# A change to a kernel

A Trainium2 kernel in raw Bass. Each change is traced through the code before it is run; then its result is given, and at the end why.

## The inputs

From the reference program:

~~~python
D_MODEL = 1024
BATCH = 1
SEQ = 256
DEPTH = 2
N_MIXERS = 2
N_HEADS = 4
QK_DIM = D_MODEL // (2 * N_HEADS)
V_DIM = D_MODEL // N_HEADS
CHUNK = 128
GATE_CAP = 15.0
CONV_WIDTH = 3
D_FF = 4 * D_MODEL
EPS = 1e-6
N_MLSTM_LAYERS = (DEPTH + 1) // 2
N_CONV_LAYERS = DEPTH // 2
QK_COLS = N_HEADS * QK_DIM
MLSTM_IN = 2 * QK_COLS + 2 * D_MODEL + 2 * N_HEADS
CONV_IN = 3 * D_MODEL
DEPTH_2 = 1
N_MEM = 256
D_MIX = D_MODEL
RET_WIDTH = D_MIX // 2
RET_HEADS = 4
RET_HEAD_DIM = RET_WIDTH // RET_HEADS
POOL_WIDTH = D_MIX - RET_WIDTH
POOL_WINDOWS = (2, 4, 8, 16)
POOL_GROUP = POOL_WIDTH // len(POOL_WINDOWS)
IN_COLS = 4 * RET_WIDTH + POOL_WIDTH
ROPE_BASE = 10000.0
XA_HEADS = 4
XA_HEAD_DIM = D_MODEL // XA_HEADS
D_FF_2 = ((8 * D_MODEL // 3 + 255) // 256) * 256
_drawn_inputs = setup_inputs
def setup_inputs(seed=0):
    out = dict(first_inputs(seed))
    for name, value in second_inputs(seed + 1).items():
        if name != "x":
            out[name + "_2"] = value
    return out
def setup_inputs(seed=0):
    import zlib
    import numpy as np
    out = dict(_drawn_inputs(seed))
    spreads = {}
    factors = {'mix_norm_g_2': 8.0,
     'ret_gn_g_2': 8.0,
     'pool_scale_2': 3.168,
     'xa_norm_g_2': 8.0,
     'mem_norm_g_2': 8.0,
     'ffn_norm_g_2': 8.0,
     'ffn_conv_b_2': 39.329}
    for name, (base, spread) in spreads.items():
        noise = np.random.default_rng([zlib.crc32(name.encode()), seed]).standard_normal(out[name].shape)
        drawn = base * np.exp(spread * noise) if base else spread * noise
        out[name] = __import__('jax').numpy.asarray(drawn.astype(out[name].dtype))
    for name, factor in factors.items():
        out[name] = (out[name] * factor).astype(out[name].dtype)
    return out
~~~

## The kernel

This version passes the check below. Parts that the changes do not touch are left out, as marked.

~~~python
import math
from contextlib import ExitStack
import numpy as np
import concourse.bass as bass
from concourse import mybir
P = 128
T = 256
TT = T // P
D = 1024
C = D // P
F1 = 4 * D
F2 = ((8 * D // 3 + 255) // 256) * 256
NH = 4
# ... lines 14 to 17 left out
XH = D // NH
# ... lines 19 to 23 left out
SLAB = 16 * P
HALF = SLAB // 2
RAW = 4
HL = 2
# ... lines 28 to 53 left out
NPAR = _c
FT = 2 * F2 // P
FC = F2 // P
NORMS = ["pre", "pre", "post", "pre", "post", "pre", "post", "pre", "post", "pre", "pre", "pre", "last"]
def build(nc, xT, memT, pos, weights, wgate, params, poolw, tri, mask, select, decay, freq, recount, out):
    f32, f32r, i32 = mybir.dt.float32, mybir.dt.float32r, mybir.dt.int32
    ALU, ACT, AX = mybir.AluOpType, mybir.ActivationFunctionType, mybir.AxisListType
    ctx = ExitStack()
    with ctx:
        place = [nc.sbuf_base + (-nc.sbuf_base) % 64]
        def sb(name, shape, dt, at=None):
            size = int(np.prod(shape[1:])) * 4
            if at is None:
                off = place[0]
                place[0] += (size + 31) // 32 * 32
            else:
                off = at[0]
                at[0] += (size + 31) // 32 * 32
            return nc.alloc_sbuf_tensor_at(name, list(shape), dt, offset=off)
# ... lines 73 to 79 stand in the diff
        memL = sb("memL", [P, C, T], f32r)
        memk = sb("memk", [P, C, T], f32)
# ... lines 82 to 98 stand in the diff
        squares = sb("squares", [P, 4, 2, T], f32, at)
        sq = [squares[:, i, :, :] for i in range(4)]
        end = at[0]
        at = [scratch]
        hrelu = [sb(f"hrelu{i}", [P, 2, T], f32, at) for i in range(2)]
        hsq = [sb(f"hsq{i}", [P, 2, T], f32, at) for i in range(2)]
        at = [scratch + C * T * 4]
        ang = sb("ang", [P, T], f32, at)
        turn = sb("turn", [P, T], f32, at)
        part = sb("part", [P, T], f32, at)
        at = [scratch]
        mem = sb("mem", [P, C, T], f32, at)
        at = [scratch]
# ... lines 112 to 117 left out
        at = [region]
# ... lines 119 to 126 left out
        at = [region]
# ... lines 128 to 166 left out
        at = [mixer]
# ... lines 168 to 174 left out
        at = [mixer]
# ... lines 176 to 183 left out
        ro = sb("ro", [P, NH, T], f32, at)
        rosq = sb("rosq", [P, NH, T], f32, at)
        at2 = [at[0]]
        rms8 = sb("rms8", [P, NH, TT], f32, at2)
        rr8 = sb("rr8", [P, NH, TT], f32, at2)
        poolwt = sb("poolwt", [P, NH, P], f32, at2)
        recountt = sb("recountt", [P, NH, 16], f32, at2)
        PADW = 16
        upl = [sb(f"upl{i}", [P, 2, PADW + T], f32, at2) for i in range(2)]
        sl = [sb(f"sl{i}", [P, PADW + T], f32, at2) for i in range(2)]
        assert at2[0] <= hidden_end, at2
        pooled, yret = ropc, rops
# ... lines 196 to 202 stand in the diff
        xp = [sb(f"xp{i}", [P, TT, T], f32, at) for i in range(2)]
        xpn = [sb(f"xpn{i}", [P, TT, T], f32, at) for i in range(2)]
        xpT = [sb(f"xpT{i}", [P, TT, T], f32, at) for i in range(2)]
        xmax = sb("xmax", [P, NH, TT], f32, at)
        xneg = sb("xneg", [P, NH, TT], f32, at)
        xsum = sb("xsum", [P, NH, TT], f32, at)
        xrec = sb("xrec", [P, NH, TT], f32, at)
        assert place[0] <= nc.sbuf_usable_end, (place, nc.sbuf_usable_end)
        po = [ctx.enter_context(nc.psum_tensor(f"po{i}", [P, 2, 512], f32)) for i in range(2)]
        pn = ctx.enter_context(nc.psum_tensor("pn", [P, 512], f32))
        pa = ctx.enter_context(nc.psum_tensor("pa", [P, 512], f32))
        pb = ctx.enter_context(nc.psum_tensor("pb", [P, 512], f32))
        pc = ctx.enter_context(nc.psum_tensor("pc", [P, 512], f32))
        bank_of = (pb, pc, pn, pa)
        s_raw = [sem(f"raw_loaded{i}") for i in range(RAW)]
        s_hi, s_lo = sem("weights_hi"), sem("weights_lo")
        s_slab = sem("slab_done")
        s_half = sem("first_half_done")
        s_first = sem("first_half_loaded")
        s_group = sem("glu_group_done")
        s_drain = {"A": sem("drained_act"), "V": sem("drained_dve")}
        s_par, s_cst, s_mem = sem("params_loaded"), sem("ident_and_wgates_loaded"), sem("memory_loaded")
        s_x = [sem(f"x_loaded{i}") for i in range(4)]
        s_set, s_causal = sem("constants_set"), sem("masks_loaded")
# ... lines 227 to 233 stand in the diff
        s_mixH, s_mix = sem("mix_hi"), sem("mix_ready")
        s_hs, s_hidH, s_hid = sem("hidden_squared"), sem("hidden_hi"), sem("hidden_ready")
        s_wgs, s_gates, s_gz, s_gt, s_gcap, s_sp = [sem("gates_" + n) for n in (
            "weights_gained", "multiplied", "biased", "tanh", "capped", "softplus")]
        s_cum, s_av, s_avT, s_mrow, s_mT, s_md, s_em = [sem("m_" + n) for n in (
            "log_sums", "a", "a_turned", "row_maxima", "maxima_turned", "minus_m", "exp_minus_m")]
        s_osig = sem("output_gate_sigmoid")
        s_S, s_darg, s_dexp, s_P, s_num, s_numk = [sem("head_" + n) for n in (
            "scores", "exponents", "decays", "probabilities", "numerator", "numerator_kept")]
        s_hms, s_hr, s_hn, s_hT, s_mixf = [sem("head_" + n) for n in ("mean_sq", "r", "normed", "turned", "gated")]
        s_u, s_cv, s_cf = [sem("conv_" + n) for n in ("input", "last_tap", "output")]
        s_pos, s_rc = sem("positions_loaded"), sem("retention_consts_loaded")
# ... lines 246 to 253 stand in the diff
        s_fc, s_fcd, s_fs, s_fh, s_fH, s_f = [sem("glu_" + n) for n in (
            "last_tap", "other_taps", "silu", "product", "hi", "ready")]
        s_gained = sem("output_gained")
        s_outv, s_outp, s_out = sem("output_ready_dve"), sem("output_ready_pool"), sem("output_stored")
        def col(name, i=0, n=1):
            return par[:, PCOL[name] + i:PCOL[name] + i + n]
        def over_pair(ap):
            return ap.rearrange("p (a t) -> p a t", a=1).to_broadcast([P, 2, T])
        def slot(g):
            return po[g % 2]
        def kept_before(norm):
            pre = sum(k == "pre" for k in NORMS[:norm])
# ... lines 266 to 279 left out
        def _(sp):
            sp.dma_start(x[:, 0:2, :], xT[:, 0:2, :]).then_inc(s_x[0], 16)
            sp.dma_start(par[:, :], params).then_inc(s_par, 16)
# ... lines 283 to 288 left out
            for dst, src in [(ident[:, :], tri[1, :, :]), (wg[:, :, :], wgate)]:
                sp.dma_start(dst, src).then_inc(s_cst, 16)
# ... lines 291 to 320 left out
        def _(pe):
# ... lines 322 to 327 left out
            def products(psum, n, w, k, aH, aL, ac, start, stop):
                wc = slice(k * 256 + n * P, k * 256 + (n + 1) * P)
                pe.matmul(psum[:, n, 0:T], wH[w][:, wc], aH[:, ac, :], start=start, stop=False)
                pe.matmul(psum[:, n, 0:T], wH[w][:, wc], aL[:, ac, :], start=False, stop=False)
                return pe.matmul(psum[:, n, 0:T], wL[w][:, wc], aH[:, ac, :], start=False, stop=stop)
            def slab(s, w, psum, aH, aL, c0=0, first=True, last=True, ready=None, between={}):
                for k in range(8):
# ... lines 335 to 338 left out
                    for n in range(2):
                        mm = products(psum, n, w, k, aH, aL, c0 + k, first and k == 0, last and k == 7)
                    if k == 3:
                        mm.then_inc(s_half, 1)
                    if k in between:
                        between[k]()
                mm.then_inc(s_slab, 1)
            def slab_by_token(s, w, psum, aH, aL, between={}):
                for k in range(8):
# ... lines 348 to 350 left out
                    for t in range(TT):
                        tc = slice(t * P, t * P + P)
                        pe.matmul(psum[:, t, 0:256], aH[:, k, tc], wH[w][:, wc], start=k == 0, stop=False)
                        pe.matmul(psum[:, t, 0:256], aL[:, k, tc], wH[w][:, wc], start=False, stop=False)
                        mm = pe.matmul(psum[:, t, 0:256], aH[:, k, tc], wL[w][:, wc], start=False, stop=k == 7)
                    if k == 3:
                        mm.then_inc(s_half, 1)
                    if k in between:
                        between[k]()
                mm.then_inc(s_slab, 1)
            def phase_slab(name, i, aH, aL, by_token=False, ready=None, between={}):
                s, g = SLAB0[name] + i, GROUP0[name] + i
                slot_free(g)
                if by_token:
                    slab_by_token(s, s % HL, slot(g), aH, aL, between)
                else:
                    slab(s, s % HL, slot(g), aH, aL, ready=ready, between=between)
            def fill(n, between={}):
                if n == 4:
                    pe.wait_ge(s_mm, 4)
                phase_slab(f"f{n}", 0, memH, memL, by_token=n >= 4, between=between)
            def norm_sums(n):
                if n:
                    pre, other = kept_before(n)
                    if NORMS[n - 1] == "pre":
                        pe.wait_ge(s_Rs, pre)
                    else:
                        pe.wait_ge(s_t, 4 * other)
                if n == 1:
                    pe.wait_ge(s_darg, NH)
                pe.wait_ge(s_sqa, squares_added(n + 1))
                pe.wait_ge(s_sq, 4 * n + 4)
                for t in range(TT):
                    tc = slice(t * P, t * P + P)
                    squared = [sq[0][:, 0, tc]]
                    if NORMS[n] != "pre":
                        squared += [sq[3][:, 0, tc], sq[3][:, 1, tc]]
                    for k, chunk in enumerate(squared):
# ... lines 389 to 397 stand in the diff
            def scores(h):
                bank, row = (pc, pn) if h % 2 else (pa, pb)
                if h == 1:
                    pe.wait_ge(s_md, 1)
                if h >= 2:
                    pe.wait_ge(s_P, h - 1)
                    pe.wait_ge(s_darg, h - 1)
                pe.matmul(bank[:, 0:T], kT[:, h, 0:P], qT[:, h, :], start=True, stop=True)
                pe.matmul(bank[:, T:T + P], kT[:, h, P:T], qT[:, h, P:T], start=True, stop=True)
                pe.matmul(row[:, 0:T], selt[:, h, :], mrow[0][:, P:P + T], start=True, stop=True).then_inc(s_S, 1)
            def numerator(h):
# ... lines 409 to 418 left out
            def turn_head(h):
# ... lines 420 to 424 left out
                for e in range(2):
                    for t in range(TT):
                        mm = pe.transpose(pn[:, e * T + t * P:e * T + t * P + P],
                                          hn[h % 2][:, t, e * P:(e + 1) * P], ident[:, :])
                mm.then_inc(s_hT, 1)
            def gates(t, chunks):
                pe.wait_ge(s_wgs, 1)
                for k in chunks:
                    mm = pe.matmul(pa[:, t * 8:t * 8 + 8], x[:, k, t * P:(t + 1) * P], wgs[:, k, :], start=k == 0, stop=k == C - 1)
                if t == TT - 1 and k == C - 1:
                    mm.then_inc(s_gates, 1)
            def log_sums():
# ... lines 437 to 441 left out
                pe.matmul(pa[:, NH:2 * NH], ones[:, :], softp[:, 0, :], start=False, stop=True).then_inc(s_cum, 1)
            def turn_a():
                pe.wait_ge(s_av, 1)
                for t in range(TT):
                    mm = pe.transpose(pb[0:NH, t * P:(t + 1) * P], av[:, t, :], ident[:, :])
                mm.then_inc(s_avT, 1)
            def turn_maxima():
                pe.wait_ge(s_mrow, 1)
                pe.wait_ge(s_Rs, 1)
                for t in range(TT):
                    mm = pe.transpose(pn[:, t * NH:(t + 1) * NH], mrow[0][:, P + t * P:P + (t + 1) * P], ident[0:NH, 0:NH])
                mm.then_inc(s_mT, 1)
# ... lines 454 to 458 left out
            for _ in range(14):
                pe.matmul(pn[:, 0:P], ones[:, :], ones[:, :], start=True, stop=True)
            phase_slab("qk", 0, xnH, xnL, ready=(s_xn, 0))
            phase_slab("qk", 1, xnH, xnL, between=norm(0) | {6: lambda: gates(0, range(4)), 7: lambda: gates(0, range(4, 8))})
            phase_slab("qk", 2, xnH, xnL, between={0: lambda: gates(1, range(4)), 1: lambda: gates(1, range(4, 8))})
            phase_slab("qk", 3, xnH, xnL, between={6: log_sums})
            phase_slab("v", 0, xnH, xnL, by_token=True, between={1: turn_a})
            phase_slab("v", 1, xnH, xnL, by_token=True, between={2: first_scores, 3: turn_maxima, 7: lambda: scores(1)})
            phase_slab("v", 2, xnH, xnL, by_token=True, between={4: lambda: scores(2)})
            phase_slab("v", 3, xnH, xnL, by_token=True, between={1: lambda: scores(3)})
            phase_slab("o", 0, xnH, xnL, between={0: lambda: numerator(0), 1: lambda: norm_sums(1), 5: lambda: norm_spread(1),
                                                  6: lambda: numerator(1)})
            phase_slab("o", 1, xnH, xnL, between={1: lambda: turn_head(0), 2: lambda: numerator(2), 6: lambda: turn_head(1),
                                                  7: lambda: numerator(3)})
# ... lines 473 to 479 stand in the diff
                for i in range(4):
                    phase_slab(name, i, mixH, mixL, ready=(s_mix, mix0) if i == 0 else None, between=between if i == 0 else {})
                fillers(names, n_norm)
            def mlp(layer, feed, n_norm, names):
                up, down = f"up{layer}", f"down{layer}"
                s0, g0 = SLAB0[up], GROUP0[up]
                d0 = DRAIN[g0][1]
                for j in range(4):
                    phase_slab(up, j, xnH, xnL, ready=(s_xn, 4 * feed) if j == 0 else None,
                               between=norm(n_norm) if j == 1 else {})
                with pe.Fori(0, 3) as i:
                    for j in range(4):
                        pe.wait_ge(s_drain["V"], i * 4 + (d0 + 4 + j - 2))
                        slab(i * 4 + (s0 + 4 + j), (s0 + j) % HL, slot(g0 + j), xnH, xnL)
                s0, g0 = SLAB0[down], GROUP0[down]
                d0 = DRAIN[g0][1]
                with pe.Fori(0, 2) as i:
                    for j in range(2):
                        slot_free(g0 + j)
                        pe.wait_ge(s_drain["A"], i * 2 + (d0 + j - 2))
                        for kk in range(4):
                            b = s0 + 4 * j + kk
                            slab(i * 8 + b, b % HL, slot(g0 + j), hH, hL, c0=8 * kk, first=kk == 0, last=kk == 3,
                                 ready=(s_hid, 16 * layer + 4 * kk) if j == 0 else None)
                fillers(names, n_norm + 1)
# ... lines 505 to 510 left out
            def ret_scores(h):
# ... lines 512 to 514 left out
                bank = pc if h % 2 else pa
                pe.matmul(bank[:, 0:T], rk[:, h, 0:P], rq[:, h, :], start=True, stop=True)
                pe.matmul(bank[:, T:T + P], rk[:, h, P:T], rq[:, h, P:T], start=True, stop=True).then_inc(s_rS, 1)
            def ret_values(h):
# ... lines 519 to 526 left out
                bank = bank_of[h]
                pe.matmul(bank[:, 0:T], rv[:, 0, h * RH:(h + 1) * RH], rs[h][:, 0:T], start=True, stop=False)
                pe.matmul(bank[:, P:T], rv[:, 1, h * RH:(h + 1) * RH], rs[h][:, T:T + P], start=False, stop=True)\
                    .then_inc(s_rO, 1)
            def pool_product(j):
                pe.wait_ge(s_pool, j + 1)
                pe.wait_ge(s_rc, 48)
                if j:
                    pe.wait_ge(s_ro, 1)
                else:
                    pe.wait_ge(s_rs, 3)
                for e in range(2):
                    mm = pe.matmul((pb if j else pa)[:, e * T:(e + 1) * T], poolwt[:, 2 * j + e, :], pooled[:, e, :], start=True, stop=True)
                mm.then_inc(s_pw, 1)
            def head_squares():
                pe.wait_ge(s_ro, NH)
                for h in range(NH):
                    for t in range(TT):
                        mm = pe.matmul(pn[:, h * TT + t:h * TT + t + 1], rosq[:, h, t * P:(t + 1) * P], ones[:, 0:1],
# ... lines 546 to 555 stand in the diff
            phase_slab("ru", 0, xnH, xnL)
            phase_slab("ru", 1, xnH, xnL, between={4: lambda: ret_scores(0), 6: lambda: ret_scores(1)})
            phase_slab("rv", 0, xnH, xnL, by_token=True, between={1: lambda: ret_scores(2), 4: lambda: ret_scores(3)})
            phase_slab("rv", 1, xnH, xnL, by_token=True, between={5: lambda: pool_product(0)})
            phase_slab("rg", 0, xnH, xnL, between={2: lambda: ret_values(0), 3: lambda: ret_values(1), 4: lambda: ret_values(2),
                                                   5: lambda: ret_values(3)})
            phase_slab("rg", 1, xnH, xnL, between={0: lambda: pool_product(1), 1: head_squares, 5: lambda: head_spread(0),
                                                   6: lambda: (head_spread(1), head_spread(2)), 7: lambda: head_spread(3)})
            for i in range(4):
                phase_slab("out2", i, mixH, mixL, ready=(s_mix, 8) if i == 0 else None)
            def xa_scores(h):
                pe.wait_ge(s_drain["V"], DRAIN[GROUP0["wq"] + h][1])
                bank = pn if h % 2 else pa
# ... lines 569 to 574 left out
                for t in range(TT):
                    for c in range(2):
                        mm = pe.matmul(bank[:, t * T:(t + 1) * T], xq[h % 2][:, c, t * P:(t + 1) * P], memk[:, 2 * h + c, :],
                                       start=c == 0, stop=c == 1)
                mm.then_inc(s_xs, 1)
            def xa_turn(h):
# ... lines 581 to 583 left out
                for m in range(TT):
                    for t in range(TT):
                        mm = pe.transpose(pb[:, m * T + t * P:m * T + (t + 1) * P], xpn[h % 2][:, t, m * P:(m + 1) * P],
                                          ident[:, :])
                mm.then_inc(s_xT, 1)
            def xa_values(h):
# ... lines 590 to 593 left out
                for c in range(2):
                    for m in range(TT):
                        mm = pe.matmul(pc[:, c * T:(c + 1) * T], memv[:, m, h * XH + c * P:h * XH + (c + 1) * P],
                                       xpT[h % 2][:, m, :], start=m == 0, stop=m == 1)
                mm.then_inc(s_xo, 1)
# ... lines 599 to 603 left out
            fill(7, {1: lambda: xa_scores(3), 2: lambda: xa_values(1), 4: lambda: xa_turn(2), 6: lambda: xa_values(2)})
# ... lines 605 to 611 left out
            with pe.Fori(0, (FT // 2 - 2) // 4) as i:
                for j in range(4):
                    pe.wait_ge(s_drain["V"], i * 4 + (d0 + j))
                    slab(i * 4 + (s0 + 2 + j), (s0 + j) % HL, slot(g0 + j), xnH, xnL)
            s0, g0 = SLAB0["fdown"], GROUP0["fdown"]
            for g in range(4):
                slot_free(g0 + g)
                for k in range(FC):
                    for n in range(2):
# ... lines 621 to 626 left out
                        mm = products(slot(g0 + g), n, s % HL, at_ // 2, hH, hL, k, k == 0, k == FC - 1)
                        if at_ == 7:
                            mm.then_inc(s_half, 1)
                        elif at_ == 15:
                            mm.then_inc(s_slab, 1)
                        elif k == FC - 1 and n == 1:
                            mm.then_inc(s_group, 1)
            norm_sums(12)
            norm_spread(12)
        @block.scalar
        def _(act):
            def split(b, i=None, turns=0, halves=(0, 1)):
                if i is None and b >= SLABS:
                    return
                loaded = 16 * (b // RAW + 1)
                for half in halves:
                    if b == 0 and half == 0:
                        act.wait_ge(s_first, 16)
                    else:
                        act.wait_ge(s_raw[b % RAW], loaded if i is None else i * (16 * turns // RAW) + loaded)
                    if b >= HL:
                        act.wait_ge((s_half, s_slab)[half], b - 1 if i is None else i * turns + (b - 1))
                    hs = slice(half * HALF, (half + 1) * HALF)
                    act.activation(wH[b % HL][:, hs], raw[b % RAW][:, hs], ACT.Copy).then_inc(s_hi, 1)
# ... lines 651 to 664 left out
            def mem_pair(p):
                act.wait_ge(s_mem, 16)
                act.wait_ge(s_sum, 1)
# ... lines 668 to 670 left out
            def keep_R(n, dst):
                act.wait_ge(s_R, n + 1)
                act.activation(dst, pn[:, 128:128 + T], ACT.Copy).then_inc(s_Rs, 1)
# ... lines 674 to 676 left out
            def keep_values(name, i, dst, r, norm_done):
                psum = group(name, i)
                act.wait_ge(s_r, norm_done)
# ... lines 680 to 682 left out
            def keep_y(psum, g, gain):
                act.activation(squares[:, g, :, :], psum[:, :, 0:T], ACT.Square).then_inc(s_sq, 1)
                for e in range(2):
                    if isinstance(g, int):
                        dst, by = y[:, 2 * g + e, :], col(gain, 2 * g + e)
                    else:
                        dst, by = y[:, bass.ts(g * 2 + e, 1), :], par[:, bass.ts(g * 2 + (PCOL[gain] + e), 1)]
# ... lines 690 to 695 left out
            act.activation(warm[:, :], ones[:, 0:1], ACT.Square)
# ... lines 697 to 717 left out
            def keep_vx(h):
                keep_values("v", h, lambda t: vx[:, t, h, 0:VD], rtok, 1)
# ... lines 720 to 726 left out
            def keep_numerator(h):
# ... lines 728 to 732 left out
                for t, bank in enumerate((pc, pb)):
                    act.activation(num[h % 2][:, t, :], bank[:, 0:VD + 1], ACT.Copy)
                    k = act.activation(junk[:, :], bank[:, 0:VD], ACT.Square, accum_out=ssq[:, h, t:t + 1])
# ... lines 736 to 780 left out
            def boundary(filler, post, gain, value=None):
                nxt = SLAB0[filler] + 2
                if value is not None:
                    split(nxt)
                    fill_values(value)
                    nxt += 1
# ... lines 787 to 790 left out
                split(nxt, halves=(0,))
                feed_squares(2)
                feed_squares(3)
                split(nxt, halves=(1,))
            def fill_values(h):
                keep_values(f"f{4 + h}", 0, lambda t: memv[:, t, h * XH:(h + 1) * XH], rmem, 2)
            def mlp(layer, gain, n_norm):
# ... lines 798 to 808 left out
                for n in range(4):
                    split(s0 + n + 2)
                    if n == 0:
                        keep_R(n_norm, Rs[:, :])
# ... lines 813 to 873 left out
            def silu_g(i):
                act.wait_ge(s_drain["V"], DRAIN[GROUP0["rg"] + i][1])
                act.activation(rsg[:, 2 * i:2 * i + 2, :], rsg[:, 2 * i:2 * i + 2, :], ACT.Silu).then_inc(s_rsg, 1)
# ... lines 877 to 887 left out
            for i in range(2):
                split(u0 + i + 4)
                keep_values("rv", i, lambda t: rv[:, t, i * 256:(i + 1) * 256], rtok, 10)
# ... lines 891 to 897 left out
            mix_hi(ret_y[0][:, :, :], 2, (s_ry, 1))
            silu_g(1)
            mix_hi(ret_y[1][:, :, :], 3, (s_ry, 2))
# ... lines 901 to 905 left out
            def softmax(h):
# ... lines 907 to 909 left out
                bank = pn if h % 2 else pa
                for t in range(TT):
                    k = act.activation(xp[h % 2][:, t, :], bank[:, t * T:(t + 1) * T], ACT.Exp, scale=XH ** -0.5,
# ... lines 913 to 948 left out
            def taps(n, i=None):
# ... lines 950 to 957 left out
                for e in range(2):
                    t = 2 * n + e
                    if i is None:
                        w, b = par[:, wcol + t:wcol + t + 1], par[:, bcol + t:bcol + t + 1]
                    else:
                        w, b = par[:, bass.ts(i * 8 + (wcol + t), 1)], par[:, bass.ts(i * 8 + (bcol + t), 1)]
# ... lines 964 to 1004 left out
        def _(dve):
# ... lines 1006 to 1010 left out
            def split(b, i=None, turns=0, halves=(0, 1)):
                if i is None and b >= SLABS:
                    return
                for half in halves:
                    hs = slice(half * HALF, (half + 1) * HALF)
                    dve.wait_ge(s_hi, 2 * b + half + 1 if i is None else i * (2 * turns) + (2 * b + half + 1))
                    dve.tensor_tensor(wL[b % HL][:, hs], raw[b % RAW][:, hs], wH[b % HL][:, hs].bitcast(f32), ALU.subtract)\
                        .then_inc(s_lo, 1)
            def feed_pair(n, p, gain):
                for c in (2 * p, 2 * p + 1):
                    dve.wait_ge(s_xnH, C * n + c + 1)
                    k = dve.scalar_tensor_tensor(xnL[:, c, :], x[:, c, :], col(gain, c), xnH[:, c, :].bitcast(f32),
                                                 ALU.mult, ALU.subtract)
                k.then_inc(s_xn, 1)
            def mem_pair(p):
                for c in (2 * p, 2 * p + 1):
                    dve.wait_ge(s_mmH, c + 1)
                    k = dve.scalar_tensor_tensor(memL[:, c, :], mem[:, c, :], col("gmem", c), memH[:, c, :].bitcast(f32),
                                                 ALU.mult, ALU.subtract)
                k.then_inc(s_mm, 1)
# ... lines 1031 to 1042 stand in the diff
            def keep(name, i, dst, R=None):
                psum = group(name, i)
                dve.tensor_tensor(dst, psum[:, :, 0:T], over_pair(Rs[:, :] if R is None else R), ALU.mult)\
                    .then_inc(s_drain["V"], 1)
            def mix_lo(src, pair, n):
                dve.wait_ge(s_mixH, n + 1)
                dve.tensor_tensor(mixL[:, 2 * pair:2 * pair + 2, :], src, mixH[:, 2 * pair:2 * pair + 2, :].bitcast(f32),
                                  ALU.subtract).then_inc(s_mix, 1)
            dve.memset(ones[:, :], 1.0)
            dve.memset(minus_half[:, :], -0.5)
            dve.memset(mrow[0][:, 0:P], 0.0)
            dve.memset(mrow[1][:, 0:P], 0.0)
            dve.memset(vx[:, :, :, VD:VD + 1], 1.0).then_inc(s_set, 1)
            dve.wait_ge(s_par, 16)
            feed_pair(0, 0, "g00")
            split(0, halves=(0,))
            feed_pair(0, 1, "g00")
            split(0, halves=(1,))
            feed_pair(0, 2, "g00")
            feed_pair(0, 3, "g00")
            split(1)
# ... lines 1064 to 1070 stand in the diff
            split(2, halves=(1,))
            dve.wait_ge(s_Rs, 1)
            keep("qk", 0, qT[:, 0:2, :])
            split(3)
            dve.wait_ge(s_gates, 1)
            for t in range(TT):
                k = dve.scalar_tensor_tensor(gz[:, t, :], pa[:, t * 8:t * 8 + 8], rtok[:, t:t + 1], col("bgates", 0, 2 * NH),
                                             ALU.mult, ALU.add)
            k.then_inc(s_gz, 1)
            keep("qk", 1, qT[:, 2:4, :])
            dve.wait_ge(s_gt, 1)
            dve.tensor_scalar(gcap[:, :, :], gt[:, :, :], CAP, None, ALU.mult).then_inc(s_gcap, 1)
# ... lines 1083 to 1104 left out
            def exponents(h):
# ... lines 1106 to 1108 left out
                row = pn if h % 2 else pb
# ... lines 1110 to 1132 left out
            def gated(h):
# ... lines 1134 to 1137 left out
                for e in range(2):
                    k = dve.scalar_tensor_tensor(mixf[:, e, :], pn[:, e * T:(e + 1) * T], col("ghn", 2 * h + e),
# ... lines 1140 to 1150 left out
            dve.tensor_tensor(mdiff[:, :, :], nb[:, :, :], pn[:, 0:TT * NH].rearrange("p (t h) -> p t h", t=TT), ALU.subtract)\
                .then_inc(s_md, 1)
            probabilities(0)
            mem_pair(2)
            exponents(1)
            split(7)
            probabilities(1)
            mem_pair(3)
            exponents(2)
            split(8, halves=(0,))
            probabilities(2)
            split(8, halves=(1,))
            exponents(3)
# ... lines 1164 to 1170 stand in the diff
            normalise(1)
            gated(0)
            split(10, halves=(1,))
            mix_lo(mixf[:, :, :], 0, 0)
            normalise(2)
            keep_o(1)
            split(11, halves=(0,))
            gated(1)
            normalise(3)
            mix_lo(mixf[:, :, :], 1, 1)
            split(11, halves=(1,))
            keep_o(2)
            split(12, halves=(0,))
            gated(2)
            split(12, halves=(1,))
            mix_lo(mixf[:, :, :], 2, 2)
            keep_o(3)
            split(13, halves=(0,))
            gated(3)
            mix_lo(mixf[:, :, :], 3, 3)
            split(13, halves=(1,))
            def boundary(n, post, filler, feeds, gain, key):
                nxt = SLAB0[filler] + 1
# ... lines 1194 to 1206 stand in the diff
                    dve.tensor_tensor(ys, ys, over_pair(pn[:, 128:128 + T]), ALU.mult).then_inc(s_t, 1)
                def add(p):
                    dve.wait_ge(s_t, 4 * post + p + 1)
                    xs, ys = x[:, 2 * p:2 * p + 2, :], y[:, 2 * p:2 * p + 2, :]
                    dve.tensor_tensor(xs, xs, ys, ALU.add).then_inc(s_xaddV, 1)
                scale(0)
                add(0)
                scale(1)
                scale(2)
                feed_pair(feeds, 0, gain)
                scale(3)
                add(2)
                if two:
                    split(nxt + 1, halves=(1,))
                for p in (1, 2, 3):
                    feed_pair(feeds, p, gain)
                fill_keys(key)
                split(nxt + 2 if two else nxt + 1)
            def out_phase(name):
                for i in range(3):
                    split(SLAB0[name] + i + 2)
# ... lines 1228 to 1234 stand in the diff
                up, down = f"up{layer}", f"down{layer}"
                s0 = SLAB0[up]
                def hidden(n, i=None):
                    dve.wait_ge(s_hidH, 16 * layer + n + 1 if i is None else i * 4 + (16 * layer + n + 1))
                    hs = slice(2 * n, 2 * n + 2) if i is None else bass.ts(i * 4 + n, 2)
                    dve.tensor_tensor(hL[:, hs, :], hsq[n % 2][:, :, :], hH[:, hs, :].bitcast(f32), ALU.subtract)\
                        .then_inc(s_hid, 1)
                def relu(n, i=None):
                    dve.wait_ge(s_slab, s0 + n + 1 if i is None else i * 4 + (s0 + n + 1))
                    dve.scalar_tensor_tensor(hrelu[n % 2][:, :, :], slot(GROUP0[up] + n)[:, :, 0:T], 0.0, over_pair(Rs[:, :]),
                                             ALU.max, ALU.mult).then_inc(s_drain["V"], 1)
                norm_and_split(n_norm, s0 + 2)
# ... lines 1247 to 1313 left out
                dst = (rq if i < 2 else rk)[:, 2 * (i % 2):2 * (i % 2) + 2, :]
                keep("rq", i, dst)
                dve.wait_ge(s_drain["V"], DRAIN[GROUP0["rq"] + i][1])
                if i == 0:
                    dve.wait_ge(s_trigd, 2)
                else:
                    dve.wait_ge(s_rqk, i)
                dve.tensor_tensor(ropc[:, :, :], dst, over_pair(cost[:, :]), ALU.mult).then_inc(s_ropc, 1)
            def decayed(h):
                dve.wait_ge(s_rS, h + 1)
                dve.wait_ge(s_rc, 48)
# ... lines 1325 to 1336 stand in the diff
                for e in range(2):
                    k = dve.scalar_tensor_tensor(ro[:, 2 * hp + e, :], ro[:, 2 * hp + e, :], col("gret", 2 * hp + e),
                                                 bank[:, e * T:(e + 1) * T], ALU.mult, ALU.mult)
                k.then_inc(s_rscaled, 1)
            def ret_out(hp):
                dve.wait_ge(s_rscaled, hp + 1)
                dve.wait_ge(s_rsg, hp + 1)
                if hp == 0:
                    dve.wait_ge(s_mix, 10)
                dve.tensor_tensor(ret_y[hp][:, :, :], ro[:, 2 * hp:2 * hp + 2, :], rsg[:, 2 * hp:2 * hp + 2, :], ALU.mult)\
                    .then_inc(s_ry, 1)
# ... lines 1348 to 1354 left out
            keep("ru", 1, upl[1][:, :, PADW:])
            split(u0 + 4, halves=(0,))
            decayed(2)
            decayed(3)
            split(u0 + 4, halves=(1,))
            split(u0 + 5)
            split(u0 + 6, halves=(0,))
            mix_lo(yret[:, :, :], 0, 8)
            keep("rg", 0, rsg[:, 0:2, :])
            split(u0 + 6, halves=(1,))
            dve.wait_ge(s_rsum, 1)
# ... lines 1366 to 1374 stand in the diff
            keep("rg", 1, rsg[:, 2:4, :])
            mix_lo(ret_y[0][:, :, :], 2, 10)
            ret_out(1)
            mix_lo(ret_y[1][:, :, :], 3, 11)
            split(u0 + 7, halves=(0,))
            split(u0 + 7, halves=(1,))
            def residual(name, i):
                psum = group(name, i)
                dve.tensor_tensor(x[:, 2 * i:2 * i + 2, :], x[:, 2 * i:2 * i + 2, :], psum[:, :, 0:T], ALU.add)\
                    .then_inc(s_drain["V"], 1)
            for i in range(4):
# ... lines 1386 to 1388 left out
            def row_max(h):
                dve.wait_ge(s_xs, h + 1)
                bank = pn if h % 2 else pa
                for t in range(TT):
                    k = dve.reduce_max(xmax[:, h, t:t + 1], bank[:, t * T:(t + 1) * T], AX.X)
# ... lines 1394 to 1440 left out
            def scaled(n, i=None):
# ... lines 1442 to 1446 left out
            def convolve(n, i=None):
# ... lines 1448 to 1450 left out
                for tap in (1, 0):
                    for e in range(2):
                        t = PCOL["fw"] + tap * FT + 2 * n + e
                        w = par[:, t:t + 1] if i is None else par[:, bass.ts(i * 8 + t, 1)]
# ... lines 1455 to 1463 left out
            scaled(0)
            convolve(0)
            scaled(1)
            split(s0 + 3)
            convolve(1)
            with dve.Fori(0, (FT // 2 - 2) // 4) as i:
                for j in range(4):
                    scaled(2 + j, i)
                    split(s0 + 4 + j, i, 4)
                    convolve(2 + j, i)
            s0 = SLAB0["fdown"]
            for s in range(s0 + 2, SLABS + 2):
                split(s)
                for p in range(4):
                    if (44 * (p + 1) - 1) // 16 == s - 2 - s0:
                        dve.wait_ge(*group_done(p))
# ... lines 1480 to 1486 stand in the diff
                ys = y[:, 2 * p:2 * p + 2, :]
                dve.tensor_tensor(ys, ys, over_pair(Rs[:, :]), ALU.mult).then_inc(s_outv, 1)
        @block.gpsimd
        def _(pool):
            chain = [0]
            def link(instruction):
                chain[0] += 1
                instruction.then_inc(s_pch, 1)
                pool.wait_ge(s_pch, chain[0])
            def add_squares(n):
                for p in (1, 2):
# ... lines 1498 to 1508 left out
            def factor(n):
                r = rmem if n == 1 else rtok
                pool.wait_ge(s_ms, n + 1)
                pool.tensor_tensor(r[:, :], ms[:, :], minus_half[:, 0:TT], ALU.pow).then_inc(s_r, 1)
# ... lines 1513 to 1520 left out
            def angles():
# ... lines 1522 to 1526 left out
                pool.wait_ge(s_sum, 8)
# ... lines 1528 to 1546 left out
            for h in range(NH):
                pool.wait_ge(s_hms, h + 1)
                pool.tensor_tensor(hr[:, h, :], hms[:, h, :], minus_half[:, 0:TT], ALU.pow).then_inc(s_hr, 1)
# ... lines 1550 to 1580 left out
            pool.wait_ge(s_rms, 1)
            pool.tensor_tensor(rr8[:, :, :].rearrange("p h t -> p (h t)"), rms8[:, :, :].rearrange("p h t -> p (h t)"),
                               minus_half[:, :], ALU.pow).then_inc(s_rr, 1)
# ... lines 1584 to 1602 left out
def _slabs(w, by=8):
    k, n = w.shape
    a = w.reshape(k // (by * P), by, P, n // 256, 256).transpose(3, 0, 2, 1, 4)
    return a.reshape(-1, P, SLAB)
def _stream(w):
    k, n = w.shape
    a = w.reshape(k // P, P, n // 256, 2, P).transpose(2, 0, 3, 1, 4).reshape(-1, 16, P, P)
    return a.transpose(0, 2, 1, 3).reshape(-1, P, SLAB)
def _lay_out(v):
# ... lines 1612 to 1617 left out
    cin = np.stack([c, xh, b], axis=1).reshape(-1, P, SLAB)
# ... lines 1619 to 1622 left out
    weights = cat([
# ... lines 1624 to 1629 left out
        np.stack([gate, val], axis=1).reshape(-1, P, SLAB), _stream(f["ffn_w_down_2"][0])])
# ... lines 1631 to 1673 left out
~~~

## The check

Each version is built for the chip and then run in the instruction-level simulator with its race detector on. The run must end, and the outputs must be finite and agree with the reference within bounds. A version can fail by a data race, a semaphore race, a deadlock, NaN or inf, wrong values, a read of memory that it has not written, or a refusal by the build. The simulator fills memory that was never written with NaN and refuses most reads of bytes that still belong to an earlier tile.

## Change 1, to the kernel above

~~~diff
--- before.py
+++ after.py
@@ -73,7 +73,15 @@
         def sem(name):
             return ctx.enter_context(nc.semaphore(name))
         raw = [sb(f"raw{i}", [P, SLAB], f32) for i in range(RAW)]
+        wH = [sb(f"wH{i}", [P, SLAB], f32r) for i in range(HL)]
+        wL = [sb(f"wL{i}", [P, SLAB], f32r) for i in range(HL)]
         x = sb("x", [P, C, T], f32)
+        par = sb("par", [P, NPAR], f32)
+        warm = sb("warm", [P, 1], f32)
+        ms = sb("ms", [P, TT], f32)
+        minus_half = sb("minus_half", [P, 2 * NH], f32)
+        rtok = sb("rtok", [P, TT], f32)
+        rmem = sb("rmem", [P, TT], f32)
         xnH = sb("xnH", [P, C, T], f32r)
         xnL = sb("xnL", [P, C, T], f32r)
         memH = sb("memH", [P, C, T], f32r)
@@ -82,17 +90,9 @@
         memv = sb("memv", [P, TT, D], f32)
         ident = sb("ident", [P, P], f32)
         ones = sb("ones", [P, P], f32)
-        par = sb("par", [P, NPAR], f32)
-        warm = sb("warm", [P, 1], f32)
-        ms = sb("ms", [P, TT], f32)
-        minus_half = sb("minus_half", [P, 2 * NH], f32)
-        rtok = sb("rtok", [P, TT], f32)
-        rmem = sb("rmem", [P, TT], f32)
-        wH = [sb(f"wH{i}", [P, SLAB], f32r) for i in range(HL)]
-        wL = [sb(f"wL{i}", [P, SLAB], f32r) for i in range(HL)]
         Rs = sb("Rs", [P, T], f32)
         Rm = sb("Rm", [P, T], f32)
-        diag = sb("diag", [P, TT, P], f32)
+        spare = sb("spare", [P, TT, P], f32)
         scratch = place[0]
         at = [scratch]
         y = sb("y", [P, C, T], f32, at)
@@ -196,7 +196,6 @@
         ret_y = (yret, pooled)
         at = [scratch]
         rs = [sb(f"rs{i}", [P, T + P], f32, at) for i in range(NH)]
-        rdiag = [sb(f"rdiag{i}", [P, TT, P], f32, at) for i in range(2)]
         assert at[0] <= scratch + C * T * 4
         at = [mixer]
         xq = [sb(f"xq{i}", [P, 2, T], f32, at) for i in range(2)]
@@ -227,7 +226,7 @@
         s_xnH, s_xn = sem("xn_hi"), sem("xn_ready")
         s_mmH, s_mm = sem("memory_hi"), sem("memory_ready")
         s_sq, s_sqa = sem("squares"), sem("squares_added")
-        s_sum, s_ms, s_r, s_diag, s_R = sem("sumsq"), sem("mean_sq"), sem("r_ready"), sem("diag_ready"), sem("R_done")
+        s_sum, s_ms, s_r, s_R = sem("sumsq"), sem("mean_sq"), sem("r_ready"), sem("R_done")
         s_Rs = sem("R_kept")
         s_t, s_xadd, s_xaddV = sem("y_scaled"), sem("x_added_pool"), sem("x_added_dve")
         s_dch, s_ach, s_pch = sem("dve_chain"), sem("act_chain"), sem("pool_chain")
@@ -246,8 +245,8 @@
         s_trig, s_trigd = sem("angles_ready"), sem("sine_cosine")
         s_rot, s_ropc, s_rops, s_rqk = [sem("rotary_" + n) for n in ("halves_swapped", "cosine_part", "sine_part", "done")]
         s_rS, s_rs, s_rO, s_ro = [sem("ret_" + n) for n in ("scores", "decayed", "output", "output_kept")]
-        s_rsum, s_rms, s_rr, s_rdiag, s_rR, s_rscaled, s_rsg, s_ry = [sem("ret_" + n) for n in (
-            "sumsq", "mean_sq", "r", "diag", "R", "scaled", "gate_silu", "gated")]
+        s_rsum, s_rms, s_rr, s_rR, s_rscaled, s_rsg, s_ry = [sem("ret_" + n) for n in (
+            "sumsq", "mean_sq", "r", "R", "scaled", "gate_silu", "gated")]
         s_pool, s_pw, s_pf = [sem("pool_" + n) for n in ("means", "multiplied", "scaled")]
         s_xs, s_xneg, s_xe, s_xpn, s_xT, s_xpT, s_xo = [sem("xa_" + n) for n in (
             "scores", "minus_max", "exp", "normed", "turned", "turned_kept", "output")]
@@ -389,9 +388,13 @@
                         mm = pe.matmul(pn[:, t:t + 1], chunk, ones[:, 0:1], start=k == 0, stop=k == len(squared) - 1)
                 mm.then_inc(s_sum, 1)
             def norm_spread(n):
-                pe.wait_ge(s_diag, n + 1)
+                if n == 0:
+                    pe.wait_ge(s_cst, 32)
+                pe.wait_ge(s_r, n + 1)
+                r = rmem if n == 1 else rtok
                 for t in range(TT):
-                    mm = pe.matmul(pn[:, 128 + t * P:128 + (t + 1) * P], ones[:, :], diag[:, t, :], start=True, stop=True)
+                    mm = pe.matmul(pn[:, 128 + t * P:128 + (t + 1) * P], r[:, t:t + 1].to_broadcast([P, P]), ident[:, :],
+                                   start=True, stop=True)
                 mm.then_inc(s_R, 1)
             def norm(n):
                 return {2: lambda: norm_sums(n), 5: lambda: norm_spread(n)}
@@ -473,7 +476,7 @@
             phase_slab("o", 2, xnH, xnL, between={5: lambda: turn_head(2)})
             phase_slab("o", 3, xnH, xnL, between={7: lambda: turn_head(3)})
             def fillers(names, n_norm):
-                fill(names[0], {1: lambda: norm_sums(n_norm), 4: lambda: norm_spread(n_norm)})
+                fill(names[0], {1: lambda: norm_sums(n_norm), 3: lambda: norm_spread(n_norm)})
                 for n in names[1:]:
                     fill(n)
             def out_phase(name, mix0, names, n_norm, between={}):
@@ -546,10 +549,11 @@
                                        start=True, stop=True)
                 mm.then_inc(s_rsum, 1)
             def head_spread(h):
-                pe.wait_ge(s_rdiag, h + 1)
+                pe.wait_ge(s_rr, 1)
                 bank, c = pc if h >= 2 else pa, h % 2 * T
                 for t in range(TT):
-                    mm = pe.matmul(bank[:, c + t * P:c + (t + 1) * P], ones[:, :], rdiag[h % 2][:, t, :], start=True, stop=True)
+                    mm = pe.matmul(bank[:, c + t * P:c + (t + 1) * P], rr8[:, h, t:t + 1].to_broadcast([P, P]), ident[:, :],
+                                   start=True, stop=True)
                 mm.then_inc(s_rR, 1)
             for i in range(4):
                 phase_slab("rq", i, xnH, xnL, ready=(s_xn, 16) if i == 0 else None, between=norm(9) if i == 1 else {})
@@ -1031,12 +1035,6 @@
             def mean_square(n):
                 dve.wait_ge(s_sum, n + 1)
                 dve.tensor_scalar(ms[:, :], pn[:, 0:TT], 1.0 / D, EPS, ALU.mult, ALU.add).then_inc(s_ms, 1)
-            def diagonal(n):
-                r = rmem if n == 1 else rtok
-                dve.wait_ge(s_r, n + 1)
-                for t in range(TT):
-                    k = dve.tensor_scalar(diag[:, t, :], ident[:, :], r[:, t:t + 1], None, ALU.mult)
-                k.then_inc(s_diag, 1)
             def group(name, i):
                 dve.wait_ge(s_slab, SLAB0[name] + i + 1)
                 return slot(GROUP0[name] + i)
@@ -1064,7 +1062,6 @@
             mean_square(0)
             split(2, halves=(0,))
             dve.wait_ge(s_cst, 32)
-            diagonal(0)
             dve.tensor_tensor(wgs[:, :, :], wg[:, :, :],
                               col("g00", 0, C).rearrange("p (c o) -> p c o", o=1).to_broadcast([P, C, 2 * NH]), ALU.mult)\
                 .then_inc(s_wgs, 1)
@@ -1164,7 +1161,6 @@
             probabilities(3)
             mean_square(1)
             split(9)
-            diagonal(1)
             normalise(0)
             keep_o(0)
             split(10, halves=(0,))
@@ -1194,13 +1190,9 @@
                 two = nxt == SLAB0[f"f{key}"]
                 split(nxt, halves=(0,))
                 mean_square(n)
+                split(nxt, halves=(1,))
                 if two:
-                    split(nxt, halves=(1,))
-                    diagonal(n)
                     split(nxt + 1, halves=(0,))
-                else:
-                    diagonal(n)
-                    split(nxt, halves=(1,))
                 dve.wait_ge(s_R, n + 1)
                 def scale(p):
                     ys = y[:, 2 * p:2 * p + 2, :]
@@ -1228,7 +1220,6 @@
             def norm_and_split(n, s):
                 mean_square(n)
                 split(s, halves=(0,))
-                diagonal(n)
                 split(s, halves=(1,))
                 dve.wait_ge(s_Rs, kept_before(n)[0] + 1)
             def mlp(layer, n_norm):
@@ -1325,12 +1316,6 @@
                 bank = pc if h % 2 else pa
                 dve.tensor_tensor(rs[h][:, 0:T], bank[:, 0:T], decayt[:, h, :], ALU.mult)
                 dve.tensor_tensor(rs[h][:, T:T + P], bank[:, T:T + P], decayt[:, h, 0:P], ALU.mult).then_inc(s_rs, 1)
-            def ret_diagonal(h):
-                if h >= 2:
-                    dve.wait_ge(s_rR, h - 1)
-                for t in range(TT):
-                    k = dve.tensor_scalar(rdiag[h % 2][:, t, :], ident[:, :], rr8[:, h, t:t + 1], None, ALU.mult)
-                k.then_inc(s_rdiag, 1)
             def ret_scaled(hp):
                 bank = pc if hp else pa
                 dve.wait_ge(s_rR, 2 * hp + 2)
@@ -1366,9 +1351,6 @@
             dve.tensor_scalar(rms8[:, :, :], pn[:, 0:NH * TT].rearrange("p (h t) -> p h t", h=NH), 1.0 / RH, EPS, ALU.mult,
                               ALU.add).then_inc(s_rms, 1)
             mix_lo(yret[:, :, :], 1, 9)
-            dve.wait_ge(s_rr, 1)
-            for h in range(NH):
-                ret_diagonal(h)
             ret_scaled(0)
             ret_out(0)
             ret_scaled(1)
@@ -1480,7 +1462,6 @@
                         xs = x[:, 2 * p:2 * p + 2, :]
                         dve.tensor_tensor(xs, xs, slot(GROUP0["fdown"] + p)[:, :, 0:T], ALU.add).then_inc(s_drain["V"], 1)
             mean_square(12)
-            diagonal(12)
             dve.wait_ge(s_Rs, kept_before(13)[0] + 1)
             for p in range(3):
                 dve.wait_ge(s_gained, p + 1)
~~~

### Trace

1. The diff in order.
   - SBUF: `wH`, `wL`, `par`, `warm`, `ms`, `minus_half`, `rtok`, `rmem` are allocated earlier. `diag` becomes `spare` with the same shape. `rdiag` is removed.
   - Semaphores: `s_diag` and `s_rdiag` are removed from their tuples.
   - PE `norm_spread`: waits `s_r` (plus `s_cst` at n = 0) and uses broadcast `r` as the first operand and `ident` as the second, into `pn[:, 128:384]`.
   - `fillers`: the spread moves from k = 4 to k = 3.
   - PE `head_spread`: waits `s_rr` and reads `rr8` and `ident`, writing `pa` or `pc`.
   - DVE: `diagonal` and `ret_diagonal` and all their calls go, with the waits on `s_r`, `s_rr` and `s_rR >= h - 1`. In `boundary`, `split(nxt, halves=(1,))` follows `mean_square` directly.

2. Allocation. Each tile is still rounded to 32 bytes and the set before `scratch` is the same. `diag` and `spare` are both [128, 2, 128] fp32, 1024 bytes per partition. `scratch` therefore stays at the same offset, and the overlays built from it do not move. Only the order of permanent tiles changes. The `rs` overlay is 4 × 384 × 4 = 6144 bytes, below the asserted C*T*4 = 8192. The name counts in the semaphore tuple also match: seven names on each side. This closes.

3. Arithmetic of the new matmul. The matmul computes `lhsT.T @ rhs`, as the Trainium skill's TensorE page states. With lhsT[k, m] = r[k, t] for every m and rhs[k, n] = ident[k, n], the result is r[n, t] on all 128 output rows. The old form gave the sum over k of 1 · ident[k, n] · r[k, t], the same value. For `t = 0` columns 128..255 are written, for `t = 1` columns 256..383, so `keep_R` still reads `pn[:, 128:384]`. Heads: c = h % 2 * 256, so h = 0 and 1 fill `pa[:, 0:512]`, h = 2 and 3 fill `pc[:, 0:512]`. Each fits a 512-word bank.

4. Is the operand legal? `r[:, t:t+1]` is [128, 1], and `to_broadcast([P, P])` gives step 0 over 128 columns. Dim 0 still steps one partition row, and the start is 4-byte aligned. `rr8[:, h, t:t + 1]` has the same form. Both operands are f32, all 128 partitions are contracted, and output goes to PSUM. The skill's operand rule asks for the row step only in dim 0, with later dims as element steps, which a zero step meets.

5. Who writes `ident` and `r` before PE reads them? `ident` comes by one of two DMAs on `s_cst`, each adding 16, so `pe.wait_ge(s_cst, 32)` needs both and cannot be satisfied by a partial mixture. Later norms follow in PE order. `rtok` and `rmem` come from Pool `factor(n)`, whose `.then_inc(s_r, 1)` follows the `pow`. `norm_spread(0)` waits for 1, `norm_spread(1)` for 2 and picks `rmem`, `norm_spread(12)` for 13. The tile chosen matches `factor`.

6. Can Pool overwrite `rtok` while PE still reads it? Take norm 3 after norm 2. `factor(3)` waits `s_ms >= 4`; DVE `mean_square(3)` waits `s_sum >= 4`; that increment is on the last matmul of `norm_sums(3)`, after `norm_spread(2)` in PE order. The skill says MATMULs start and complete in program order. The old read is done, and the same chain holds for norm 0 before 2 and for 11 before 12.

7. Removing the DVE wait on `s_r` also removed protection for `ms`. Can `mean_square(n+1)` overwrite `ms` during `factor(n)`? It waits `s_sum >= n + 2`, raised by PE only after `norm_spread(n)` waited `s_r >= n + 1`. Pool's read ended before that increment. For n = 0, the DVE use of `rtok` in `gz` comes after `dve.wait_ge(s_Rs, 1)`; `s_Rs` follows `s_R`, which follows PE's `s_r` wait. The read is still ordered after Pool's write.

8. Does PE write bank `pn` while DVE still reads the sums? `s_ms` is attached to the DVE instruction reading `pn[:, 0:TT]`; Pool waits for it, then raises `s_r`, and only then does PE write. The read is complete. At norm 1, `norm_sums(1)` has already waited `s_darg >= 4`, so the exponent reads are finished too.

9. Does the filler at k = 3 create a cycle? In `slab`, `mm.then_inc(s_half, 1)` is issued before `between[3]`. Let the filler be slab f. PE raises `s_sum` from k = 1, then at k = 3 waits for `s_r`. DVE reaches `mean_square(n)` after `split(f + 1, halves=(0,))`, whose high half needs `s_half >= f`, meaning slabs 0..f-1 have passed their half. That is already true. The following `split(f + 1, halves=(1,))` needs `s_slab >= f`, also true. For `two`, `split(f + 2, halves=(0,))` needs `s_half >= f + 1`, raised at k = 3 of f before PE's wait. `mean_square` precedes both. ACT may stall on full slab f, but it does not hold back Pool's `factor`. There is no cycle in the printed lines; some ACT boundary lines are left out.

10. Startup: `norm_spread(0)` is at k = 5 of qk slab 1. DVE has finished `split(1)` before `mean_square(0)`, so Pool can produce `s_r = 1`. PE needed `s_cst` indirectly before as well. The last norm has `mean_square(12)` after the final residual additions, with no dependence on `s_R`.

11. Heads. `head_squares` waits `s_ro >= 4`, so the four ret outputs in `pb, pc, pn, pa` have been kept, before `head_spread` at k = 5..7 reuses `pa` and `pc`. `pool_product(1)` uses `pb`. `rr8` is written whole by one Pool instruction on `s_rr`; PE waits 1. The h-dependent throttle on `rdiag` buffers goes with those buffers. The instruction raising `s_ro` is in left-out lines, but the head reductions already depend on all four.

12. DVE `ret_scaled(0)` waits `s_rR >= 2`, and PE's later writes for h = 2 and 3 are in `pc`, while DVE reads `pa`. `ret_scaled(1)` waits 4. Both follow PE's `s_rr` wait, so the removed DVE wait is covered transitively. Later overlay writers depend on later slabs on PE, hence on finished reads of `rr8`.

13. The riskiest new access is PE's direct read of the Pool-written `rtok`, together with its later overwrite. The `s_r` wait closes the first side and the chain `s_sum` → `s_ms` → `factor` closes the second. The head-bank reuse is closed by `s_ro >= 4`. Nothing printed leads to a failure, so the forecast is a pass, with remaining doubt in left-out lines and the builder's handling of a zero-step stationary operand.

Verdict before the run: it passes the check (chance of passing: 90 in 100).

### Result

The version passed the check. It also gave the right result on a Trainium2 chip.

## Why change 1 passed

A near version failed with a data race:

~~~text
RaceCondition: Single-core race (core 0)
READ(ident_70) without proper synchronization with prior op WRITE(ident_70) that updates ident_and_wgates_loaded to 16, but this READ only waited on ident_and_wgates_loaded >= 0. The prior op is SDMA packets on HWDGE queue of SP (qSPDynamicHW) engines 0,1,2,3,4,5,6,7,8,9,10,11,12,13,14,15 (#8 on engine 0).
Prior Instruction I-188 :  SP DMACopy out=[dt.float32@ident_70_set:[[128, 128], [1, 128]]] in=[dt.float32@in_tri_set+16384:[[128, 128], [1, 128]]] queue=qSPDynamicHW mode=Copy oob_is_err=True cce_op=AluOpType.bypass single_packet=False ant_dge_precooked=True  update:S[ident_and_wgates_loaded]+=16
[cut]
~~~

From that version to this one:

~~~diff
--- before.py
+++ after.py
@@ -389,4 +389,6 @@
                 mm.then_inc(s_sum, 1)
             def norm_spread(n):
+                if n == 0:
+                    pe.wait_ge(s_cst, 32)
                 pe.wait_ge(s_r, n + 1)
                 r = rmem if n == 1 else rtok
@@ -475,5 +477,5 @@
             phase_slab("o", 3, xnH, xnL, between={7: lambda: turn_head(3)})
             def fillers(names, n_norm):
-                fill(names[0], {1: lambda: norm_sums(n_norm), 4: lambda: norm_spread(n_norm)})
+                fill(names[0], {1: lambda: norm_sums(n_norm), 3: lambda: norm_spread(n_norm)})
                 for n in names[1:]:
                     fill(n)
~~~

The most fragile place is the first read of `ident` on PE. In the old kernel DVE ran `dve.wait_ge(s_cst, 32)` and then `diagonal(0)`, and PE waited on `s_diag`, so the load of `ident` reached PE through that chain.

Now `norm_spread(0)` reads `ident` itself. Its `pe.wait_ge(s_r, n + 1)` does not cover the load: `s_r` comes from Pool after `s_ms`, and DVE raises `s_ms` in `mean_square(0)`, before its own `s_cst` wait. The wait in `gates`, on `s_wgs`, would carry the load, but it stands at k = 6 of qk slab 1, after the spread at k = 5. What holds is `pe.wait_ge(s_cst, 32)` under `if n == 0`; 32 needs both 16-count DMAs. Later PE reads follow that wait in PE's program.

The near version lacks those two lines. Its message names the `ident_70` write by I-188 and a read that "only waited on ident_and_wgates_loaded >= 0"; the reader is not printed, but is likely the matmul in `norm_spread(0)`. The rule comes from the message and the code: a reader must be ordered after the DMA's completion, here through its semaphore. The Trainium skill's DMA page agrees that only the full count means the data has landed. The filler move from 4 to 3 has no part in that message.

The trace in hindsight. The forecast was right. Step 5 decided it: it takes `pe.wait_ge(s_cst, 32)` as the guard of `ident`, with two DMAs of 16 each. Step 13 names the `rtok` read as riskiest, while the near run shows the danger at `ident`; the trace also never noted that `s_r` does not carry `s_cst`. The pass settles the doubt in steps 4 and 13 about the zero-step first operand, for build, simulator and chip, and that the k = 3 filler does not deadlock. Steps 9 and 11 rested partly on left-out ACT lines and on the unprinted instruction that raises `s_ro`.

To carry over. When a change makes an engine read a DMA-loaded tile directly where it used to read another engine's product, check that each new reader's waits carry the load's semaphore, and, where the reader has no wait of its own on it, that the remaining chain was not signalled before that load was awaited.
